# A change to a kernel

A Trainium2 kernel in raw Bass. Each change is traced through the code before it is run; then its result is given, and at the end why.

## The inputs

From the reference program:

~~~python
D_MODEL = 2048
BATCH = 1
SEQ = 256
DEPTH = 1
D_MIX = D_MODEL
D_POOL = D_MIX // 2
POOL_WINDOWS = (2, 4, 8, 16)
N_POOL_GROUPS = len(POOL_WINDOWS)
POOL_GROUP = D_POOL // N_POOL_GROUPS
D_ATTN = D_MIX - D_POOL
HEAD_DIM = 128
N_HEADS = D_ATTN // HEAD_DIM
IDX_HEADS = 16
IDX_DIM = 64
TOPK_MAX = 256
Q_BLOCK = 128
D_FF = 5632
CONV_WIDTH = 3
EPS = 1e-6
D_IN = D_POOL + 3 * D_ATTN + IDX_HEADS * IDX_DIM + IDX_DIM + IDX_HEADS
D_MIX_2 = D_MODEL
CONV_W = D_MIX_2 // 2
CONV_GROUPS = 16
GLA_HEADS = 4
GLA_DV = D_MIX_2 - CONV_W
HEAD_V = GLA_DV // GLA_HEADS
GLA_DK = GLA_DV // 2
HEAD_K = GLA_DK // GLA_HEADS
GATE_RANK = 16
GATE_TAU = 16
CHUNK = 64
CONV_K = 3
D_IN_2 = 3 * CONV_W + 2 * GLA_DK + 2 * GLA_DV + GATE_RANK
_drawn_inputs = setup_inputs
def setup_inputs(seed=0):
    out = dict(first_inputs(seed))
    for name, value in second_inputs(seed + 1).items():
        if name != "x":
            out[name + "_2"] = value
    return out
def setup_inputs(seed=0):
    import zlib
    import numpy as np
    out = dict(_drawn_inputs(seed))
    spreads = {}
    factors = {'pool_scale': 4.679,
     'q_norm_g': 8.0,
     'k_norm_g': 8.0,
     'ffn_norm_g': 4.056,
     'conv_b': 8.0,
     'b_mod_2': 4.57,
     'mix_pre_w_2': 13.27,
     'mix_post_w_2': 40.816,
     'gate_w2_2': 2.964,
     'gate_b_2': 200.0,
     'gla_norm_w_2': 200.0,
     'ffn_pre_w_2': 20.405,
     'ffn_post_w_2': 42.136}
    for name, (base, spread) in spreads.items():
        noise = np.random.default_rng([zlib.crc32(name.encode()), seed]).standard_normal(out[name].shape)
        drawn = base * np.exp(spread * noise) if base else spread * noise
        out[name] = jnp.asarray(drawn.astype(out[name].dtype))
    for name, factor in factors.items():
        out[name] = (out[name] * factor).astype(out[name].dtype)
    return out
~~~

## The kernel

This version passes the check below. Parts that the changes do not touch are left out, as marked.

~~~python
from contextlib import ExitStack
import numpy as np
import concourse.bass as bass
from concourse import mybir
F32 = mybir.dt.float32
F32R = mybir.dt.float32r
ALU = mybir.AluOpType
ACT = mybir.ActivationFunctionType
AX_X = mybir.AxisListType.X
P = 128
D = 2048
S = 256
# ... lines 13 to 19 left out
HD = 128
# ... lines 21 to 25 left out
GLA_DV = 256
# ... lines 27 to 31 left out
BLOCK = 512
KC = 4
CHUNK_EL = KC * BLOCK
HALF = CHUNK_EL // 2
RAW_SLOTS = 4
HL_SLOTS = 4
BLOCK_CHUNKS = KT // KC
# ... lines 39 to 46 left out
A_ATTN, A_FFN, A_PSC, A_MPRE, A_FPRE, A_MPOST, A_GB, A_QG, A_KG, A_GLA, A_CW = 0, 16, 32, 40, 56, 72, 88, 92, 93, 94, 96
# ... lines 48 to 119 left out
def two_blocks(nc, consts, x_in, out, w):
    with ExitStack() as ctx:
# ... lines 122 to 124 left out
        def sem(name):
            if name not in sems:
                sems[name] = ctx.enter_context(nc.semaphore(name))
            return sems[name]
        raw = sb("raw", [P, RAW_SLOTS, CHUNK_EL])
# ... lines 130 to 234 left out
        ATTEND = ((0, 0, 0, 4), (1, 0, 1, 5), (0, 1, 0, 5), (1, 1, 2, 6))
        raw_full = [sem(f"raw_full{s}") for s in range(RAW_SLOTS)]
# ... lines 237 to 255 left out
        def halved(name, i0):
            return i0 >= 0 and any(a <= i0 < b and layout == "S" for a, b, layout in RUNS[name])
        def halved_before(name, i0, blk):
            return 2 * sum(halved(n, i) for n in ("in1", "in2") if n <= name for i in range(6 if n < name else i0)) + blk
        HALVED_LOW = {"in1": 10240, "in2": 22016}
        def low_half_block(name, sub):
            return reg(HALVED_LOW[name] + BLOCK * sub, BLOCK).rearrange("p (f s) -> p f s", f=2)
        def run_pairs(eng, name, body):
            for a, b, layout in RUNS[name]:
                if b - a == 1:
                    body(a, a, 0, layout)
                else:
                    with eng.Fori(a, b) as i:
                        body(a, i, i - a, layout)
        def block_end(ph, i0, blk):
            return 2 * (ph.pairs[i0].m0 + 4 * (blk + 1))
        def blocks_before(name):
            return PH[name].pairs[0].b0
        REST = {"in1": rest1, "in2": rest2}
        BEFORE_DOWN = {"down1": PH["up1"].pairs[-1], "down2": PH["up2"].pairs[-1]}
        def down_end(name):
            return 2 * (PH[name].m0 + FT)
        block = ctx.enter_context(nc.Block())
        @block.sync
        def _(sp):
            def slot_free(n, r=0, stride=16):
                if n < RAW_SLOTS:
                    return
                kind, at = ORDER[n - RAW_SLOTS]
                if kind == "g":
                    sp.wait_ge(lo_ready, 2 * (at + 1) + r * stride)
                else:
                    sp.wait_ge(mod_step, at + 1 + r * UNIT_OPS)
# ... lines 289 to 309 stand in the diff
                sp.dma_start(raw[:, n % RAW_SLOTS, :], src).then_inc(raw_full[n % RAW_SLOTS], 16)
            def pairs(name, wt, column, step=0, beside=None):
                ph = PH[name]
                def body(i0, i, r, layout):
                    pair = ph.pairs[i0]
                    for n, kind, at in pair_items(pair):
                        if kind == "g":
                            blk, c = divmod(at - pair.m0, 4)
                            k0 = K_ORDER[name][c] * KC * P
                            src = wt[k0:k0 + KC * P, bass.ds(settled(column(i0, blk) + step * r), BLOCK)]
                            slot_free(n, r)
                            if layout == "S":
                                k0, n0 = c % 2 * 2 * KC * P, column(i0, blk) + S * (c // 2)
                                sp.dma_start(raw[:, n % RAW_SLOTS, :].rearrange("p (k n) -> p k n", k=2 * KC),
                                             wt[k0:k0 + 2 * KC * P, n0:n0 + S].rearrange("(k p) n -> p k n", p=P)).then_inc(
                                                 raw_full[n % RAW_SLOTS], 16)
                                continue
                            load_columns(n, src)
                            if beside and n in beside:
                                beside[n]()
                        else:
                            load_mod(n, at % 4, pair.unit, r)
                run_pairs(sp, name, body)
            def down(name, wt):
                ph = PH[name]
                def load(n, kt, r):
                    src = wt[bass.ds(settled(kt * P), P), :]
                    slot_free(n, r)
                    sp.dma_start(raw[:, n % RAW_SLOTS, :], src).then_inc(raw_full[n % RAW_SLOTS], 16)
                for j in range(4):
                    load(ph.n0 + j, j, 0)
                with sp.Fori(0, (FT - 4) // DOWN_BODY) as r:
# ... lines 342 to 346 left out
            def load_rest(name, wt, c0, cols):
                with nc.allow_non_contiguous_dma(reason="the last few columns of w_in"):
                    sp.dma_start(REST[name].rearrange("p (k n) -> p k n", k=KT),
                                 wt[:, c0:c0 + cols].rearrange("(k p) n -> p k n", p=P)).then_inc(sem(f"rest_{name}"), 16)
            def load_parameters():
# ... lines 352 to 365 left out
                for dst, src in loads:
                    sp.dma_start(dst, src).then_inc(sem("second_params"), 16)
                load_rest("in1", w["w_in"], IN1_REST, IDX_REST)
                sp.dma_start(c_row[:], w["c_2"].rearrange("(o d) -> o d", o=1).partition_broadcast(P)).then_inc(sem("c_loaded"), 16)
            def load_pool():
                sp.wait_ge(w_used, 2 * (PH["in1"].rest + 1))
                sp.dma_start(pool_w, w["pool_w"].rearrange("g (c p) d -> p g c d", p=P)).then_inc(sem("pool_w_loaded"), 16)
            loads = [(con[:, 0:C_LVL], consts[:, 0:C_LVL]),
                     (stage[A_ATTN:A_ATTN + KT, 0, :], w["attn_norm_g"].rearrange("(r p) -> r p", p=P))]
            assert len(loads) == N_FIRST
            for dst, src in loads:
                sp.dma_start(dst, src).then_inc(sem("first_params"), 16)
            pairs("in1", w["w_in"], lambda i, blk: IN1_STARTS[i] + BLOCK * blk, beside={RAW_SLOTS - 1: load_parameters, PH["in1"].pairs[2].n0 + 7: load_pool})
            pairs("out1", w["w_out"], lambda i, blk: 1024 * i + BLOCK * blk)
            pairs("up1", w["w_up"], lambda i, blk: BLOCK * i + F * blk, BLOCK)
            sp.wait_ge(sem("pv_done"), 4)
            sp.dma_start(gate_w2, w["gate_w2_2"]).then_inc(sem("gate_loaded"), 16)
            load_rest("in2", w["w_in_2"], IN2_REST, GATE_RANK)
            down("down1", w["w_down"])
            pairs("in2", w["w_in_2"], lambda i, blk: IN2_STARTS[i] + BLOCK * blk)
            pairs("out2", w["w_out_2"], lambda i, blk: 1024 * i + BLOCK * blk)
            pairs("up2", w["w_up_2"], lambda i, blk: BLOCK * i + F * blk, BLOCK)
            down("down2", w["w_down_2"])
            for t in range(TT):
                for n in range(4):
                    cols = slice(BLOCK * n, BLOCK * (n + 1))
                    sp.wait_ge(sem("x_out"), 4 * t + n + 1)
                    sp.dma_start(out[t * P:(t + 1) * P, cols], x[:, t, cols]).then_inc(sem("stored"), 16)
            sp.wait_ge(sem("stored"), 16 * 4 * TT)
        @block.scalar
        def _(act):
            seq = [0]
            def link(ins):
                seq[0] += 1
                ins.then_inc(sem("act_step"), 1)
# ... lines 401 to 409 stand in the diff
                nc.scalar.activation(w_hi[:, hh % HL_SLOTS, :], raw[:, n % RAW_SLOTS, half * HALF:(half + 1) * HALF], ACT.Copy).then_inc(hi_ready, 1)
            def rest_rounds(name, cols):
                act.wait_ge(sem(f"rest_{name}"), 16)
                n_el = KT * cols // 2
                for half in range(2):
                    hh = 2 * PH[name].rest + half
                    act.wait_ge(w_used, hh - HL_SLOTS + 1)
                    nc.scalar.activation(w_hi[:, hh % HL_SLOTS, 0:n_el], REST[name][:, half * n_el:(half + 1) * n_el],
                                         ACT.Copy).then_inc(hi_ready, 1)
            def lead(name, halves=range(4)):
                for h in halves:
                    round_half(PH[name].m0 + h // 2, h % 2)
            def pairs(name, epi, narrow=0, between=None):
                ph = PH[name]
                def body(i0, i, r, layout):
                    pair = ph.pairs[i0]
                    for c in range(8):
                        if i0 > 0 or c >= {"in1": 4, "in2": 3}.get(name, 2):
                            for half in range(2):
                                round_half(pair.m0 + c, half, r, raw_stride(pair))
                        if c == 1 and halved(name, i0 - 1):
                            low_out_halved(name, i0 - 1, 1, 1)
                        elif c == 1 and i0 > 0:
                            epi(ph, 1, i0 - 1, i - 1, r)
                        if layout == "S" and c in (3, 5, 7):
                            low_out_halved(name, i0, c // 7, c // 2 % 2 == 0)
                        elif c == 5:
                            epi(ph, 0, i0, i, r)
                        if between:
                            between(8 * i0 + c)
                    if narrow and i0 == 0:
                        rest_rounds(name, narrow)
                run_pairs(act, name, body)
            def low_out_halved(name, i0, blk, sub):
                sub = int(sub)
                pair, n = PH[name].pairs[i0], halved_before(name, i0, blk)
                act.wait_ge(w_used, 2 * (pair.m0 + 4 * blk + 2 * (sub + 1)))
                if n:
                    act.wait_ge(sem("halved_first"), n) if sub == 0 else act.wait_ge(epi_done, pair.b0 + blk)
                nc.scalar.activation(low_half_block(name, sub), main(sub).rearrange("p (f l s) -> p f l s", f=2, l=2)[:, :, 1, :],
                                     ACT.Copy).then_inc(sem("halved_low"), 1)
            def last_epi(name, epi):
                i = RUNS[name][-1][1] - 1
                low_out_halved(name, i, 1, 1) if halved(name, i) else epi(PH[name], 1, i, i, 0)
            flat = xt.rearrange("p k s -> p (k s)")
            def square(src, at, total):
                n = src.shape[-1]
                return nc.scalar.activation(flat[:, at:at + n], src, ACT.Square, accum_out=sm(total))
            def square_of_x(p, t, j, cols):
                square(x[:, t, cols], D * t + cols.start, N_SS + 8 * p + 4 * t + j).then_inc(sem(f"sq{p}{t}"), 1)
            def deviation(p, t):
                act.wait_ge(sem("ss_ready"), 2 * p + t + 1)
                nc.scalar.activation(sm(SD + 2 * p + t), sm(SS + 2 * p + t), ACT.Sqrt, bias=sm(EPS_AT), scale=1.0 / D).then_inc(sem("sd_ready"), 1)
            def post_deviation(n):
                act.wait_ge(sem("post_ss"), n + 1)
                nc.scalar.activation(sm(P_SD + n), sm(P_RSTD + n), ACT.Sqrt, bias=sm(EPS_AT), scale=1.0 / D).then_inc(sem("post_sd"), 1)
            def normed_part(p, c):
                act.wait_ge(sem("rstd_ready"), 2 * p + 2)
                cols = slice(BLOCK * c, BLOCK * (c + 1))
# ... lines 469 to 478 stand in the diff
                lead(name, (1,))
                for k in range(1, KT // 2):
                    act.wait_ge(sem("turned"), k + 1)
                    for kk in range(2):
                        kt = 2 * k + kk
                        nc.scalar.activation(xt[:, kt, :], turn_bank(0, k)[:, S * kk:S * (kk + 1)], ACT.Copy,
                                             scale=gain[:, kt:kt + 1]).then_inc(sem("xt_rest"), 1)
                    act.wait_ge(sem("xt_rest"), 2 * k)
                    nc.scalar.activation(a_raw[:, 2 * k:2 * k + 2, 0, :], xt[:, 2 * k:2 * k + 2, :], ACT.Copy).then_inc(act_hi, 1)
                    if k > 1:
                        lead(name, (k,))
            def scaled_hi(k):
                act.wait_ge(sem("xt_scaled"), k + 1)
                nc.scalar.activation(a_hi[:, 2 * k:2 * k + 2, :], xt[:, 2 * k:2 * k + 2, :], ACT.Copy).then_inc(act_hi, 1)
            def norm(p, name, scale, shift=None):
                def evict(k):
                    act.wait_ge(sem("turned"), 8 * p + k + 1)
                    for kk in range(2):
                        kt = 2 * k + kk
                        ins = nc.scalar.activation(xt[:, kt, :], turn_bank(p, k)[:, S * kk:S * (kk + 1)], ACT.Identity,
                                                   bias=shift[:, kt:kt + 1], scale=scale[:, kt:kt + 1])
                    ins.then_inc(sem("xt_act"), 1)
                    act.wait_ge(sem("xt_act"), 4 * (p - 2) + k // 2 + 1)
                normed_part(p, 1)
                for k in range(KT // 2):
                    if shift is None:
                        act.wait_ge(sem("turned"), 8 * p + k + 1)
                        for kk in range(2):
                            kt = 2 * k + kk
                            ins = nc.scalar.activation(a_hi[:, kt, :], turn_bank(p, k)[:, S * kk:S * (kk + 1)], ACT.Copy,
                                                       scale=scale[:, kt:kt + 1])
                    elif k == 0:
# ... lines 511 to 526 left out
            def split_mixed(src, kts):
                for k in kts:
                    at = 2 * (k % 4)
                    nc.scalar.activation(a_hi[:, 2 * k:2 * k + 2, :], src[:, at:at + 2, :], ACT.Copy).then_inc(act_hi, 1)
# ... lines 531 to 545 left out
            def last_tap(q, ph, blk, i0, i, r, tiles):
                layer = q + 1
                dst = (c_gate, c_val)[blk]
# ... lines 549 to 553 left out
                for f in tiles:
                    tap = col[:, last, bass.ds(4 * i + f + FT * blk, 1)]
                    bias = col[:, 3, bass.ds(4 * i + f + FT * blk, 1)] if layer == 1 else 0.0
                    nc.scalar.activation(dst[:, f, :], up_sum[blk][:, f, :], ACT.Identity, bias=bias,
# ... lines 558 to 634 left out
            def qk_out(n):
                dst, wcol = ((kT, colA(A_KG)), (qT, colA(A_QG)))[n // 4]
                b, t = divmod(n % 4, 2)
                act.wait_ge(sem("qk_turned"), n + 1)
                nc.scalar.activation(dst[:, 4 * b:4 * b + 4, t * P:(t + 1) * P], side(n % 4).rearrange("p (h s) -> p h s", h=4),
# ... lines 640 to 648 left out
            def attn_out(n):
                t, hg, b, _ = ATTEND[n]
# ... lines 651 to 719 left out
            def block_sums(at):
                if at in (7, 11, 15):
                    j = (at - 7) // 4
                    act.wait_ge(epi_done, blocks_before("out1") + j + 1)
                    for t in range(TT):
                        square_of_x(1, t, j, slice(BLOCK * j, BLOCK * (j + 1)))
# ... lines 726 to 729 left out
            square_of_x(1, 0, 3, slice(3 * BLOCK, D))
# ... lines 731 to 733 left out
            square_of_x(1, 1, 3, slice(3 * BLOCK, D))
# ... lines 735 to 739 left out
            for t in range(TT):
                for n in range(4):
                    act.wait_ge(sem("x2_new"), 4 * t + n + 1)
                    square_of_x(2, t, n, slice(BLOCK * n, BLOCK * (n + 1)))
# ... lines 744 to 819 left out
            for t in range(TT):
# ... lines 821 to 825 left out
                for n in range(4):
                    act.wait_ge(sem("x3_new"), 4 * t + n + 1)
                    square_of_x(3, t, n, slice(BLOCK * n, BLOCK * (n + 1)))
# ... lines 829 to 851 left out
        def _(dve):
# ... lines 853 to 858 left out
            def low_half(m, half, r=0):
                n, hh = RAW_OF[m], 2 * m + half
                dve.wait_ge(hi_ready, hh + 1 + r * 16)
                v.tensor_tensor(w_lo[:, hh % HL_SLOTS, :], raw[:, n % RAW_SLOTS, half * HALF:(half + 1) * HALF],
                                w_hi[:, hh % HL_SLOTS, :].bitcast(F32), ALU.subtract).then_inc(lo_ready, 1)
            def rest_lows(name, cols):
                n_el = KT * cols // 2
# ... lines 866 to 873 left out
            def mod_chunk(k, r):
                n, c = RAW_OF_MOD[k], k % 4
                dve.wait_ge(raw_full[n % RAW_SLOTS], 16 * (n // RAW_SLOTS + 1) + r * 48)
                rows = raw[:, n % RAW_SLOTS, :]
# ... lines 878 to 926 left out
            def normed(p, t, cols):
                v.tensor_scalar(hn[:, t, cols], x[:, t, cols], sm(RSTD + 2 * p + t), None, ALU.mult).then_inc(sem("hn_dve"), 1)
            HALVES = (slice(0, D // 2), slice(D // 2, D))
            def normed_block(p, c):
                normed(p, 1, slice(BLOCK * c, BLOCK * (c + 1)))
# ... lines 932 to 978 left out
            def split_mixed(name, src, kts, done):
                for n, k in enumerate(kts):
                    at = 2 * (k % 4)
                    dve.wait_ge(act_hi, 8 * FILL[name] + done + n + 1)
                    v.tensor_tensor(a_lo[:, 2 * k:2 * k + 2, :], src[:, at:at + 2, :], a_hi[:, 2 * k:2 * k + 2, :].bitcast(F32),
# ... lines 984 to 1002 left out
            def tap(q, ph, blk, i0, i, r, j):
                row = ((4, 5), (7, 8))[q][j]
                shift = 2 - j
                dst = (c_gate, c_val)[blk]
                n = q * 22 + 2 * i0 + blk
                dve.wait_ge(sem("conv_first" if j else "conv_second"), 4 * n + 4 + 8 * r)
                for f in range(4):
                    ins = v.scalar_tensor_tensor(
                        out=dst[:, f, shift:], in0=up_sum[blk][:, f, 0:S - shift], scalar=col[:, row, bass.ds(4 * i + f + FT * blk, 1)],
                        in1=dst[:, f, shift:], op0=ALU.mult, op1=ALU.add)
                    if j:
                        ins.then_inc(sem("conv_second"), 1)
                    elif f == 3:
# ... lines 1016 to 1042 left out
                            if h == 6 and due:
                                tap(q, *ended, 1)
                        if between:
                            between(8 * i0 + c)
                run_pairs(dve, name, body)
            def down(name, q, up_name):
                ph, up_ph = PH[name], PH[up_name]
                def split_g(j, kt, r):
                    dve.wait_ge(sem("g_hi"), FT * q + j + 1 + DOWN_BODY * r)
                    v.tensor_tensor(a_lo[:, j % 4, :], g[:, bass.ds(kt, 1), :].rearrange("p f s -> p (f s)"),
                                    a_hi[:, j % 4, :].bitcast(F32), ALU.subtract).then_inc(sem("g_split"), 1)
                for j in range(4):
                    split_g(j, j, 0)
                lead(name, range(3))
                up_add(q, up_ph, 1, 10, 10, 0)
                lead(name, range(3, 4))
                tap(q, up_ph, 0, 10, 10, 0, 0)
                for half in range(2):
                    low_half(ph.m0 + 2, half)
                tap(q, up_ph, 1, 10, 10, 0, 1)
                for half in range(2):
                    low_half(ph.m0 + 3, half)
                tap(q, up_ph, 1, 10, 10, 0, 0)
                gated(q, up_ph, 10, 10, 0)
                with dve.Fori(0, (FT - 4) // DOWN_BODY) as r:
                    for n, kind, at in down_items(ph):
                        if kind == "m":
                            mod_chunk(at, r)
                            continue
                        split_g(at - ph.m0, r * DOWN_BODY + (at - ph.m0), r)
                        for half in range(2):
                            low_half(at, half, r)
# ... lines 1075 to 1081 stand in the diff
                first = slice(0, BLOCK)
                dve.wait_ge(sem("turned"), 1)
                for kt in range(2):
                    v.tensor_scalar(xt[:, kt, :], turn_bank(0, 0)[:, S * kt:S * (kt + 1)], gain[:, kt:kt + 1], None,
                                    ALU.mult).then_inc(sem("xt_first"), 1)
                dve.wait_ge(sem("w_first"), 1)
                v.tensor_tensor(w_lo[:, 0, first], raw[:, 0, first], w_hi[:, 0, first].bitcast(F32), ALU.subtract)
                dve.wait_ge(sem("first_hi"), 1)
                v.tensor_tensor(a_raw[:, 0, 1, :], xt[:, 0, :], a_raw[:, 0, 0, :].bitcast(F32), ALU.subtract).then_inc(sem("first_ready"), 1)
                dve.wait_ge(hi_ready, 1)
                v.tensor_tensor(w_lo[:, 0, BLOCK:HALF], raw[:, 0, BLOCK:HALF], w_hi[:, 0, BLOCK:HALF].bitcast(F32),
                                ALU.subtract).then_inc(lo_ready, 1)
                dve.wait_ge(act_hi, 1)
                v.tensor_tensor(a_raw[:, 1, 1, :], xt[:, 1, :], a_raw[:, 1, 0, :].bitcast(F32), ALU.subtract).then_inc(act_ready, 1)
                lead(name, (1,))
                for k in range(1, KT // 2):
                    dve.wait_ge(act_hi, k + 1)
                    v.tensor_tensor(a_raw[:, 2 * k:2 * k + 2, 1, :], xt[:, 2 * k:2 * k + 2, :], a_raw[:, 2 * k:2 * k + 2, 0, :].bitcast(F32),
                                    ALU.subtract).then_inc(act_ready, 1)
                    if k > 1:
                        lead(name, (k,))
                    for n in ((), (), (0, 1), (2, 3), (4,), (5,), (6,), (7,))[k]:
                        square_of_x(n)
                for t in range(TT):
                    mean_square(0, t)
            def rstd_diagonal(t):
                reciprocal(0, t)
                v.tensor_scalar(rstd_diag[:, t, :], ident, sm(RSTD + t), None, ALU.mult).then_inc(sem("diag_ready"), 1)
            def scaled(k):
                dve.wait_ge(sem("rstd_out"), 1)
                v.tensor_tensor(xt[:, 2 * k:2 * k + 2, :], xt[:, 2 * k:2 * k + 2, :], rstd_row.unsqueeze(1).to_broadcast([P, 2, S]),
                                ALU.mult).then_inc(sem("xt_scaled"), 1)
# ... lines 1114 to 1175 left out
            def mixer1(at):
# ... lines 1177 to 1208 left out
                if at in (19, 26):
                    n = (at - 19) // 7
                    dve.wait_ge(sem("qk_sq"), n + 1)
                    src = (kT, qT)[n].rearrange("p h s -> p (h s)").rearrange("p (n d) -> p n d", d=HD)
                    ss = sm(QK_SS + 16 * n, 16)
                    link(v.tensor_reduce(ss, src, AX_X, ALU.add))
# ... lines 1215 to 1233 left out
            cols = slice(3 * BLOCK, D)
            dve.wait_ge(sem("out1_first"), 1)
            v.tensor_tensor(x[:, 0, cols], main(1)[:, 0:BLOCK], x[:, 0, cols], ALU.add).then_inc(sem("x1_new"), 1)
# ... lines 1237 to 1241 left out
            v.tensor_tensor(x[:, 1, cols], main(1)[:, BLOCK:2 * BLOCK], x[:, 1, cols], ALU.add).then_inc(epi_done, 1)
# ... lines 1243 to 1252 left out
            def add_down(t, n):
# ... lines 1254 to 1257 left out
                cols, at = slice(BLOCK * n, BLOCK * (n + 1)), D * t + BLOCK * n
                v.tensor_tensor(x[:, t, cols], ps[:, at:at + BLOCK], x[:, t, cols], ALU.add).then_inc(sem("x2_new"), 1)
# ... lines 1260 to 1412 left out
            def gated_out(t, j, blk):
                cols = slice(BLOCK * j, BLOCK * (j + 1))
                return v.tensor_tensor(y[:, t, cols], main(blk)[:, BLOCK * t:BLOCK * (t + 1)], g_row[:, cols], ALU.mult)
# ... lines 1416 to 1427 left out
            def add_gated(t, n, c):
                cols = slice(BLOCK * c, BLOCK * (c + 1))
                return v.scalar_tensor_tensor(out=x[:, t, cols], in0=y[:, t, cols], scalar=sm(P_RSTD + n), in1=x[:, t, cols],
# ... lines 1431 to 1460 left out
            for t in range(TT):
                for n in range(4):
# ... lines 1463 to 1465 left out
                    cols, at = slice(BLOCK * n, BLOCK * (n + 1)), D * t + BLOCK * n
                    v.tensor_tensor(y[:, t, cols], ps[:, at:at + BLOCK], g_row[:, cols], ALU.mult).then_inc(sem("y_gated"), 1)
# ... lines 1468 to 1472 left out
        def _(pool):
# ... lines 1474 to 1508 left out
        def _(pe):
            mmul = nc.tensor.matmul
            def three(dst, lhs_hi, lhs_lo, rhs_hi, rhs_lo, start, stop):
                mmul(dst, lhs_hi, rhs_hi, start=start, stop=False, skip_group_check=True)
                mmul(dst, lhs_hi, rhs_lo, start=False, stop=False, skip_group_check=True)
                return mmul(dst, lhs_lo, rhs_hi, start=False, stop=stop, skip_group_check=True)
            def rest(name, cols):
                a = a_raw if name == "in1" else a_hl
                for half in range(2):
                    hh = 2 * PH[name].rest + half
                    pe.wait_ge(lo_ready, hh + 1)
                    for kk in range(KT // 2):
                        kt = KT // 2 * half + kk
                        wc = slice(kk * cols, (kk + 1) * cols)
                        mm = three(side(0)[0:cols, 0:S], w_hi[:, hh % HL_SLOTS, wc], w_lo[:, hh % HL_SLOTS, wc], a[:, kt, 0, :],
                                   a[:, kt, 1, :], kt == 0, kt == KT - 1)
                    mm.then_inc(w_used, 1)
            def half_T(dst, hh, kts, first, last, tiles=range(TT), a=None):
                for kk, kt in enumerate(kts):
                    hi, lo = (a_hi[:, kt, :], a_lo[:, kt, :]) if a is None else (a[:, kk, 0, :], a[:, kk, 1, :])
                    for t in tiles:
                        tok = slice(t * P, (t + 1) * P)
                        wc = slice(kk * BLOCK, (kk + 1) * BLOCK)
                        mm = three(dst[:, t * BLOCK:(t + 1) * BLOCK], hi[:, tok], lo[:, tok],
# ... lines 1533 to 1535 left out
            def half_W(dst, hh, kts, first, last):
                a = a_hl if hh >= 16 else a_raw
                for kk, kt in enumerate(kts):
# ... lines 1539 to 1542 left out
                    for ft in range(4):
                        wc = slice(kk * BLOCK + ft * P, kk * BLOCK + (ft + 1) * P)
                        mm = three(dst[:, ft * S:(ft + 1) * S], w_hi[:, hh % HL_SLOTS, wc], w_lo[:, hh % HL_SLOTS, wc],
                                   a[:, kt, 0, :], a[:, kt, 1, :], first and kk == 0 and ft % 2 == 0, last and kk == len(kts) - 1)
                return mm
            def half_M(dst, hh, kts, first, last, r):
                def columns(kk, ft):
                    return slice(kk * BLOCK + ft * P, kk * BLOCK + (ft + 1) * P)
                def rounded():
                    for kk, kt in enumerate(kts):
                        for ft in range(4):
                            mm = mmul(dst[:, BLOCK * ft:BLOCK * (ft + 1)], w_hi[:, hh % HL_SLOTS, columns(kk, ft)],
# ... lines 1555 to 1557 left out
                def remaining():
                    pe.wait_ge(lo_ready, hh + 1 + 16 * r)
                    for kk, kt in enumerate(kts):
                        for ft in range(4):
                            mm = mmul(dst[:, BLOCK * ft + S:BLOCK * (ft + 1)], w_lo[:, hh % HL_SLOTS, columns(kk, ft)], a_hi[:, kt, :],
# ... lines 1563 to 1569 left out
            def half_S(dst, hh, kts, first, last):
                def columns(kk, ft):
                    return slice(kk * S + ft * P, kk * S + (ft + 1) * P)
                def rounded():
                    for kk, kt in enumerate(kts):
                        for ft in range(2):
                            mm = mmul(dst[:, BLOCK * ft:BLOCK * (ft + 1)], w_hi[:, hh % HL_SLOTS, columns(kk, ft)],
                                      a_hl[:, kt, :, :].rearrange("p l s -> p (l s)"), start=first and kk == 0,
                                      stop=last and kk == len(kts) - 1, skip_group_check=True)
                    return mm
                def remaining():
                    pe.wait_ge(lo_ready, hh + 1)
                    for kk, kt in enumerate(kts):
                        for ft in range(2):
                            mm = mmul(dst[:, BLOCK * ft + S:BLOCK * (ft + 1)], w_lo[:, hh % HL_SLOTS, columns(kk, ft)], a_hi[:, kt, :],
                                      start=False, stop=False, skip_group_check=True)
                    return mm
                if hh % 2 == 0:
                    rounded()
                    return remaining()
                remaining()
                return rounded()
            def by_tokens(name, pair):
                for t in range(TT):
                    for c in (2, 3):
                        for half in range(2):
                            hh = 2 * (pair.m0 + 4 + c) + half
                            if t == 0:
                                pe.wait_ge(lo_ready, hh + 1)
                            kts = [KC * K_ORDER[name][c] + 2 * half + kk for kk in range(2)]
                            mm = half_T(main(1), hh, kts, False, c == 3 and half == 1, (t,))
                            if t == 1:
# ... lines 1602 to 1608 stand in the diff
                def body(i0, i, r, layout):
                    pair = ph.pairs[i0]
                    for blk in range(2):
                        b = pair.b0 + blk
                        if layout == "M":
                            n = summed + 2 * i0 + blk
                            if i0 == 0:
                                pe.wait_ge(epi_done, pair.b0)
                            else:
                                pe.wait_ge(sem("up_summed"), n - 1 + 2 * r)
                        elif b >= 2:
                            pe.wait_ge(epi_done, b - 1 + 2 * r)
                        if layout == "T" and blk == 0 and (halved(name, i0 - 1) or i0 == 0 and name == "out2"):
                            pe.wait_ge(sem("halved_first"), halved_before("in2" if name == "out2" else name, 6 if name == "out2" else i0, 0))
                        if layout == "S" and halved_before(name, i0, blk):
                            pe.wait_ge(sem("halved_first"), halved_before(name, i0, blk))
                        tail = name in ("out1", "out2") and i0 == 1 and blk == 1
                        for c in range(2 if tail else BLOCK_CHUNKS):
                            for half in range(2):
                                hh = 2 * (pair.m0 + 4 * blk + c) + half
                                if hh:
                                    pe.wait_ge(hi_ready if layout in ("M", "S") and half == 0 else lo_ready, hh + 1 + 16 * r)
                                if hh and blk == 0 and (i0 == 0 or name == "in1" and i0 == 1):
                                    pe.wait_ge(act_ready, 8 * (f + i0) + 2 * c + half + 1)
                                kts = [KC * K_ORDER[name][c] + 2 * half + kk for kk in range(2)]
                                begin, end = c + half == 0, c == BLOCK_CHUNKS - 1 and half == 1
                                if layout == "S":
                                    if c == 2 and half == 0:
                                        pe.wait_ge(epi_done, b)
                                    kts = [2 * KC * (c % 2) + KC * half + kk for kk in range(KC)]
                                    mm = half_S(main(c // 2), hh, kts, c % 2 + half == 0, c % 2 + half == 2)
                                elif layout == "M":
                                    mm = half_M(quad(blk), hh, kts, begin, end, r)
                                elif name == "out2" and begin:
# ... lines 1643 to 1646 left out
                                if norm is not None and i0 == 0 and blk == 0 and c < 2:
                                    for k in LATE[norm][2 * c + half]:
                                        if norm == 0:
                                            turn_x(k)
# ... lines 1651 to 1660 left out
            def down(name, q):
                ph = PH[name]
                def half_down(j, half, r, tiles=range(TT)):
                    hh = 2 * (ph.m0 + j) + half
                    pe.wait_ge(lo_ready, hh + 1 + 16 * r)
                    for t in tiles:
                        for n in range(2):
                            at = t * D + half * HALF + n * BLOCK
                            tok = slice(t * P, (t + 1) * P)
                            wc = slice(n * BLOCK, (n + 1) * BLOCK)
# ... lines 1671 to 1686 left out
                for j in range(2, 4):
                    both(j, 0)
                with pe.Fori(0, (FT - 4) // DOWN_BODY - 1) as r:
                    for j in range(4, 4 + DOWN_BODY):
                        both(j, r)
                for j in range(FT - DOWN_BODY, FT - 2):
                    both(j, 0)
                last = range(FT - 2, FT)
                for t in range(TT):
                    tok = slice(t * P, (t + 1) * P)
                    for n in range(4):
                        bank = ps[:, t * D + n * BLOCK:t * D + (n + 1) * BLOCK]
                        wc = slice(n % 2 * BLOCK, (n % 2 + 1) * BLOCK)
                        for j in last:
                            slot = (2 * (ph.m0 + j) + n // 2) % HL_SLOTS
                            end = j == FT - 1
                            if t == 0 and n == 0:
                                pe.wait_ge(sem("g_split"), FT * q + j + 1)
                            if t == 0 and n % 2 == 0:
                                pe.wait_ge(lo_ready, 2 * (ph.m0 + j) + n // 2 + 1)
                            mm = mmul(bank, a_hi[:, j % 4, tok], w_hi[:, slot, wc], start=False, stop=False, skip_group_check=True)
                            if t == 1 and n in (1, 3) and end:
                                mm.then_inc(w_used, 1)
                            mm = mmul(bank, a_hi[:, j % 4, tok], w_lo[:, slot, wc], start=False, stop=False, skip_group_check=True)
                            if t == 1 and n == 3 and end:
                                mm.then_inc(w_used, 1)
                            mm = mmul(bank, a_lo[:, j % 4, tok], w_hi[:, slot, wc], start=False, stop=end, skip_group_check=True)
                        if t == 1 and n == 3:
                            mm.then_inc(w_used, 1)
                        else:
                            mm.then_inc(sem(f"{name}_bank"), 1)
            def keep_busy(n):
# ... lines 1719 to 1725 stand in the diff
                    for kk in range(2):
                        at = S * kk + P * t
                        mm = nc.tensor.transpose(turn_bank(0, k)[:, at:at + P], x[:, t, (2 * k + kk) * P:(2 * k + kk + 1) * P], ident)
                mm.then_inc(sem("turned"), 1)
            def turn(p, t, ks):
                for k in ks:
                    if t == 0:
                        pe.wait_ge(sem("hn_dve"), 4 * (p - 1) + (3 if p == 3 and k > 3 else k // 4 + 1))
                        if turned_there(p, k) >= 0:
                            pe.wait_ge(act_ready, 8 * (0, 3, 4, 6)[p] + turned_there(p, k) + 1)
                        if p == 2 and 2 <= k < 6:
                            pe.wait_ge(sem("x2_new"), 6 if k < 4 else 8)
                    elif k // 2 % 2:
                        pe.wait_ge(sem("hn_act"), 2 * (p - 1) + k // 4 + 1)
                    else:
                        pe.wait_ge(sem("hn_dve"), 4 * (p - 1) + (4 if k > 3 else 2 if p == 3 else 3))
                    for kk in range(2):
                        at = S * kk + P * t
                        mm = nc.tensor.transpose(turn_bank(p, k)[:, at:at + P], hn[:, t, (2 * k + kk) * P:(2 * k + kk + 1) * P], ident)
                    if t == 1:
# ... lines 1746 to 1758 stand in the diff
                    mm = mmul(side(3)[:, t * P:(t + 1) * P], ones, rstd_diag[:, t, :], start=True, stop=True, skip_group_check=True)
                mm.then_inc(sem("rstd_spread"), 1)
            def turn_columns():
                pe.wait_ge(sem("second_params"), 16 * N_SECOND)
                pe.wait_ge(act_ready, 8)
                for n in range(9):
                    at = SIDE + P * n
                    mm = nc.tensor.transpose(ps[:, at:at + rows[n]], stage[0:rows[n], n, :], ident[0:rows[n], 0:rows[n]])
                mm.then_inc(sem("cols_turned"), 1)
            def index_scores(n):
                t, b = divmod(n, 8)
                K = P * (t + 1)
                if n >= 4:
                    pe.wait_ge(sem("relu_ready"), n - 3)
                for j in range(2):
                    h = 4 * (b // 2) + b % 2 + 2 * j
                    half = slice(IDX_DIM * (h % 2), IDX_DIM * (h % 2 + 1))
                    mm = mmul(side(n % 4)[:, S * j:S * j + K], zw(0)[half, h // 2, t * P:(t + 1) * P], kidxT[half, 0:K],
                              start=True, stop=True, skip_group_check=True)
                mm.then_inc(sem("is_done"), 1)
            def qk_turn(n):
                b, t = divmod(n % 4, 2)
                pe.wait_ge(sem("qk_normed"), n // 4 + 1)
                pe.wait_ge(sem("relu_ready"), 16)
                if n >= 4:
                    pe.wait_ge(sem("qkT_ready"), n - 3)
                for h in range(4):
                    at = t * 512 + h * HD
                    mm = nc.tensor.transpose(side(n % 4)[:, h * P:(h + 1) * P], z[:, 2 + 2 * (n // 4) + b, at:at + HD], ident)
                mm.then_inc(sem("qk_turned"), 1)
            def scores(u):
                t, h0, nh, K = attention_unit(u)
# ... lines 1791 to 1872 left out
            keep_busy(2)
            turn(1, 1, range(4))
            keep_busy(3)
# ... lines 1876 to 1878 left out
            keep_busy(3)
            turn(2, 1, range(4))
            keep_busy(3)
            def vv(t, h):
                return z[:, 2 + h // 2, 512 * t + GLA_DV * (h % 2):512 * t + GLA_DV * (h % 2 + 1)]
            def level_scores(n):
# ... lines 1885 to 1892 left out
                for h in range(GLA_HEADS):
# ... lines 1894 to 1897 left out
                    for t in range(TT):
                        tok = slice(t * P, (t + 1) * P)
# ... lines 1900 to 1907 left out
            def mixer2(at):
# ... lines 1909 to 1919 left out
                if at == 37:
                    pe.wait_ge(sem("lvl_sum"), len(LEVELS))
                    sc = reg(A5, 1024).rearrange("p (h t i) -> p h t i", h=GLA_HEADS, t=TT)
                    for t in range(TT):
                        for h in range(GLA_HEADS):
                            dst = side(2 * t, 1024)[:, GLA_DV * h:GLA_DV * (h + 1)]
                            mm = mmul(dst, sc[:, h, t, :], vv(t, h), start=True, stop=t == 0, skip_group_check=True)
                            if t == 1:
                                mm = mmul(dst, cross[:, h, :], vv(0, h), start=False, stop=True, skip_group_check=True)
# ... lines 1929 to 1939 left out
            keep_busy(11)
            turn(3, 0, range(4))
            turn(3, 1, range(4))
            keep_busy(3)
# ... lines 1944 to 1948 left out
def kernel(**inputs):
# ... lines 1950 to 1957 left out
    x_in = dram("in_x", x.reshape(S, D))
# ... lines 1959 to 1968 left out
    two_blocks(nc, consts, x_in, out, w)
    r = run_bass_kernel_spmd(nc, [arrays], core_ids=[0])
    return r.results[0]["out_x"].reshape(x.shape)
~~~

## The check

Each version is built for the chip and then run in the instruction-level simulator with its race detector on. The run must end, and the outputs must be finite and agree with the reference within bounds. A version can fail by a data race, a semaphore race, a deadlock, NaN or inf, wrong values, a read of memory that it has not written, or a refusal by the build. The simulator fills memory that was never written with NaN and refuses most reads of bytes that still belong to an earlier tile.

## Change 1, to the kernel above

~~~diff
--- before.py
+++ after.py
@@ -289,21 +289,24 @@
             def settled(value):
                 return value if type(value) is int else sp.snap(value)
             def load_columns(n, src):
-                if n == 0:
-                    dst = raw[:, 0, :].rearrange("p (k n) -> p k n", k=KC)
+                if n < 2:
+                    dst = raw[:, n, :].rearrange("p (k n) -> p k n", k=KC)
                     src = src.rearrange("(k p) n -> p k n", p=P)
-                    load_x(0)
-                    sp.dma_start(dst[:, 0:2, :], src[:, 0:2, :]).then_inc(sem("first_half"), 16)
-                    load_x(1)
-                    sp.dma_start(dst[:, 2:4, :], src[:, 2:4, :]).then_inc(raw_full[0], 16)
+                    load_x(2 * n)
+                    for kk in ((0, 1), (1, 2)) if n == 0 else ((0, 2),):
+                        sp.dma_start(dst[:, slice(*kk), :], src[:, slice(*kk), :]).then_inc(sem(f"half_loaded{n}"), 16)
+                    load_x(2 * n + 1)
+                    sp.dma_start(dst[:, 2:4, :], src[:, 2:4, :]).then_inc(raw_full[n], 16)
+                    if n == 1:
+                        load_x(4)
                     return
                 sp.dma_start(raw[:, n % RAW_SLOTS, :].rearrange("p (k n) -> p k n", k=KC),
                              src.rearrange("(k p) n -> p k n", p=P)).then_inc(raw_full[n % RAW_SLOTS], 16)
-                if n in (1, 2):
-                    load_x(n + 1)
-            def load_x(j):
-                cols = slice(BLOCK * j, BLOCK * (j + 1))
-                sp.dma_start(x[:, :, cols], x_in.rearrange("(t p) d -> p t d", p=P)[:, :, cols]).then_inc(sem(f"x_loaded{j}"), 16)
+                if n == 2:
+                    load_x(5)
+            def load_x(i):
+                cols = slice(S * i, S * (i + 1)) if i < 4 else slice(BLOCK * (i - 2), BLOCK * (i - 1))
+                sp.dma_start(x[:, :, cols], x_in.rearrange("(t p) d -> p t d", p=P)[:, :, cols]).then_inc(sem(f"x_loaded{i}"), 16)
             def load_mod(n, c, unit, r):
                 src = w["w_mod_2"][bass.ds(settled(unit * BLOCK + c * P + r * BLOCK), P), :]
                 slot_free(n, r)
@@ -401,9 +404,9 @@
                 act.wait_ge(sem("act_step"), seq[0])
             def round_half(m, half, r=0, raw_add=0):
                 n, hh = RAW_OF[m], 2 * m + half
-                if hh == 0:
-                    act.wait_ge(sem("first_half"), 16)
-                elif half == 0 or hh == 1:
+                if hh == 2:
+                    act.wait_ge(sem("half_loaded1"), 16)
+                elif half == 0 or hh in (1, 3):
                     act.wait_ge(raw_full[n % RAW_SLOTS], 16 * (n // RAW_SLOTS + 1) + r * raw_add)
                 if hh >= HL_SLOTS:
                     act.wait_ge(w_used, hh - HL_SLOTS + 1 + r * 16)
@@ -469,10 +472,11 @@
                 nc.scalar.activation(hn[:, 1, cols], x[:, 1, cols], ACT.Copy, scale=sm(RSTD + 2 * p + 1)).then_inc(sem("hn_act"), 1)
             def fill_first(name, gain):
                 first = slice(0, BLOCK)
-                act.wait_ge(sem("first_half"), 16)
+                act.wait_ge(sem("half_loaded0"), 16)
                 nc.scalar.activation(w_hi[:, 0, first], raw[:, 0, first], ACT.Copy).then_inc(sem("w_first"), 1)
                 act.wait_ge(sem("xt_first"), 1)
                 nc.scalar.activation(a_raw[:, 0, 0, :], xt[:, 0, :], ACT.Copy).then_inc(sem("first_hi"), 1)
+                act.wait_ge(sem("half_loaded0"), 32)
                 nc.scalar.activation(w_hi[:, 0, BLOCK:HALF], raw[:, 0, BLOCK:HALF], ACT.Copy).then_inc(hi_ready, 1)
                 act.wait_ge(sem("xt_first"), 2)
                 nc.scalar.activation(a_raw[:, 1, 0, :], xt[:, 1, :], ACT.Copy).then_inc(act_hi, 1)
@@ -1075,7 +1079,8 @@
             def square_of_x(n):
                 j, t = divmod(n, TT)
                 cols = slice(BLOCK * j, BLOCK * (j + 1))
-                dve.wait_ge(sem(f"x_loaded{j}"), 16)
+                for i in ((0, 1), (2, 3), (4,), (5,))[j]:
+                    dve.wait_ge(sem(f"x_loaded{i}"), 16)
                 v.scalar_tensor_tensor(out=reg(BLOCK * n, BLOCK), in0=x[:, t, cols], scalar=1.0, in1=x[:, t, cols], op0=ALU.mult,
                                        op1=ALU.mult, accum_out=sm(N_SS + 4 * t + j)).then_inc(sem(f"sq0{t}"), 1)
             def fill_first(name, gain):
@@ -1602,7 +1607,7 @@
                                 mm.then_inc(w_used, 1)
                     if t == 0:
                         mm.then_inc(sem(f"{name}_first"), 1)
-            LATE = (((), (4, 5), (), (6, 7)), ((4,), (5,), (6,), (7,))) + (((), (4, 5), (6,), (7,)),) * 2
+            LATE = (((2,), (3, 4), (), (5, 6, 7)), ((4,), (5,), (6,), (7,))) + (((), (4, 5), (6,), (7,)),) * 2
             def pairs(name, narrow=0, between=None, summed=None, norm=None):
                 ph = PH[name]
                 f = FILL[name]
@@ -1719,7 +1724,7 @@
                 for _ in range(n):
                     mmul(main(0)[:, 512:768], ident, con[:, 0:256], start=True, stop=True, skip_group_check=True)
             def turn_x(k):
-                pe.wait_ge(sem(f"x_loaded{k // 2}"), 16)
+                pe.wait_ge(sem(f"x_loaded{k if k < 4 else k // 2 + 2}"), 16)
                 if k >= 6:
                     pe.wait_ge(act_ready, k - 5)
                 for t in range(TT):
@@ -1746,13 +1751,14 @@
                         mm.then_inc(sem("turned"), 1)
             rows = [A_ROWS, B_ROWS] + [CONV_ROWS] * 7
             pe.wait_ge(sem("blank"), 1)
-            for _ in range(12):
+            for _ in range(3):
                 mmul(main(0)[:, 512:768], reg(0, P), reg(0, S), start=True, stop=True, skip_group_check=True)
             pe.wait_ge(sem("first_params"), 16 * N_FIRST)
             nc.tensor.transpose(main(0)[:, 0:KT], stage[0:KT, 0, :], ident[0:KT, 0:KT]).then_inc(sem("cols_turned"), 1)
-            for k in range(4):
-                turn_x(k)
             keep_busy(2)
+            turn_x(0)
+            keep_busy(2)
+            turn_x(1)
             def spread_rstd():
                 pe.wait_ge(sem("diag_ready"), TT)
                 for t in range(TT):
~~~

### Trace

1. The hunks in the diff's order.
 - `load_columns`: chunks n = 0 and n = 1 are now both split. Semaphore `first_half` becomes `half_loaded0` and `half_loaded1`. The destinations are `raw` slots 0 and 1.
 - `load_x`: six pieces, `x_loaded0..5`. Pieces 0–3 are 256 columns and pieces 4–5 are 512.
 - `round_half`: hh 2 waits on `half_loaded1`, and hh 3 waits on `raw_full[1]`.
 - ACT `fill_first`: waits `half_loaded0` at 16, then at 32.
 - DVE `square_of_x`: waits on the new x pieces.
 - `LATE[0]`: k = 2..7 are now turned inside the first matmul rounds.
 - `turn_x`: the new semaphore index.
 - PE prologue: 3 warm-up matmuls instead of 12, and only `turn_x(0)` and `turn_x(1)`, each after `keep_busy(2)`.

2. Loads, run by hand. At n = 0, `slot_free` returns because n < 4. The issue order on SP is `load_x(0)`, `dst[:, 0:1, :]` (+16 on `half_loaded0`), `dst[:, 1:2, :]` (+16 on `half_loaded0`), `load_x(1)`, `dst[:, 2:4, :]` (+16 on `raw_full[0]`). At n = 1: `load_x(2)`, `dst[:, 0:2, :]` (+16 on `half_loaded1`), `load_x(3)`, `dst[:, 2:4, :]` (+16 on `raw_full[1]`), `load_x(4)`. At n = 2 the whole chunk is loaded, then `load_x(5)`. Column coverage of x: 0–255, 256–511, 512–767, 768–1023, then i = 4 gives 1024–1535 and i = 5 gives 1536–2047. Every column is written once. The destination and source slices have equal shapes, [128, 1, 512] or [128, 2, 512].

3. Question: what does the wait at 16 on `half_loaded0` prove? Its reader is ACT: `act.wait_ge(sem("half_loaded0"), 16)` followed by `w_hi[:, 0, first]` from `raw[:, 0, first]`, elements 0–511, which only the kk = (0, 1) DMA writes. SP has no wait between that DMA and the kk = (1, 2) DMA, so both are in flight on one semaphore.
 Each has 128 partitions, so each spreads over 16 engines and each engine posts its own +1. Eight increments from the first and eight from the second already reach 16. The Trainium skill's DMA page names this case: two DMAs in flight sharing one semaphore let the lower threshold pass before the first has landed. It also says that completion on an HWDGE queue is not FIFO. Issue order on SP therefore closes nothing.

4. Another line might still order it. Before that wait, `fill_first` has only the definition of `first`, and no earlier wait on the first DMA is printed in this function. The later `act.wait_ge(sem("half_loaded0"), 32)` covers both DMAs, but it comes after the read of elements 0–511. DVE's `w_lo[:, 0, first]` hangs on `w_first`, which that ACT instruction raises, so it inherits the same weakness. The old code used `first_half` for one DMA and `raw_full[0]` for the other, so each threshold had one source. The wait at 16 is now a wait that different increments can meet.

5. Other shared semaphores, for comparison. `first_params` and `second_params` are waited on at their totals, and `stored` at 16 * 4 * TT. `raw_full[s]` gets its next increment only after `slot_free`. `half_loaded1` has one DMA and one threshold, and each `x_loaded{i}` has one DMA. The fault is confined to `half_loaded0`.

6. `round_half` indices. hh = 0 no longer has its own branch; it would fall to `raw_full[0]`, which is safe and stricter. `fill_first` makes hh 0 itself, and `lead(name, (1,))` starts at h = 1, so hh 1 waits `raw_full[0]` ≥ 16 for elements 1024–2047. hh 2 (elements 0–1023 of slot 1) waits `half_loaded1` and hh 3 waits `raw_full[1]`. Both match their writers. DVE's `low_half` follows `hi_ready`, and so follows ACT's waits.

7. Question: can the later turns deadlock? Up front `turned` reaches 2. Taking identity `K_ORDER` for in1 (its definition is unseen) and turns after each half's matmuls:
 - hh 1 needs `act_ready` ≥ 2, which is k = 1, already turned.
 - After hh 0, k = 2 is turned; hh 2 needs 3, which is k = 2.
 - After hh 1, k = 3 and 4 are turned; hh 3 needs 4, which is k = 3.
 - hh 4 needs 5, which is k = 4.
 - After hh 3, k = 5, 6, 7 are turned; hh 5, 6 and 7 need 6, 7 and 8.
 
 ACT at k = 4 rounds hh 4, needing `w_used` ≥ 1 from hh 0. At k = 7 it needs 4, from hh 3. No cycle appears on the printed lines.

8. Bank reuse: `turn_x(6)` waits `act_ready` ≥ 1 and `turn_x(7)` waits ≥ 2, so the readers of turns 0 and 1 have finished. The definition of `turn_bank` is left out. Whether banks 2 and 3 avoid `main(0)` cannot be read directly, though the k − 5 wait implies a rotation of six banks, and turns 4 to 7 already ran beside that accumulation.

9. `turn_x(k)` reads columns 256k to 256k + 255. For k = 0..3 it waits `x_loaded{k}`; k = 4, 5 wait piece 4 and k = 6, 7 wait piece 5. `square_of_x` with j = 0 waits pieces 0 and 1, j = 1 pieces 2 and 3, j = 2 piece 4, j = 3 piece 5. All bytes are covered.

10. The PE prologue: `keep_busy` reads `ident` and `con` after `first_params` is waited on at its total, and writes `main(0)[:, 512:768]`, away from the transposed columns at 0:KT. Fewer warm-ups remove only matmuls; the `blank` wait stays.

11. Ranking. The only fault that follows from printed lines is the intermediate wait on `half_loaded0`. It is met at the start of the kernel, and a semaphore check would see two unordered DMA increments able to meet one wait. The unordered read of `raw` is its consequence, so the semaphore race should be reported first. What remains uncertain is whether the check treats DMAs of one queue as ordered.

Verdict before the run: it fails with a semaphore race (chance of passing: 13 in 100).

### Result

The version failed with a semaphore race.

~~~text
SemaphoreRace: Activation (I-1124) waits for semaphore $113 half_loaded0 >= 16, which can be met by SP (I-55) (incremented it to 16) and also by SP (I-56) (incremented it to 32): on hardware the wait may pass after either.
~~~

## Trying a fix

Step 3 found this. I-1124 is ACT's wait `half_loaded0 >= 16`; I-55 and I-56 are SP's `(0, 1)` and `(1, 2)` DMAs. The repair gives the first DMA its own semaphore, keeping the early start on 512 elements; waiting for 32 would lose that. No printed sibling shares the slip.

~~~diff
--- before.py
+++ after.py
@@ -295,5 +295,6 @@
                     load_x(2 * n)
                     for kk in ((0, 1), (1, 2)) if n == 0 else ((0, 2),):
-                        sp.dma_start(dst[:, slice(*kk), :], src[:, slice(*kk), :]).then_inc(sem(f"half_loaded{n}"), 16)
+                        sp.dma_start(dst[:, slice(*kk), :], src[:, slice(*kk), :]).then_inc(
+                            sem("quarter_loaded" if kk == (0, 1) else f"half_loaded{n}"), 16)
                     load_x(2 * n + 1)
                     sp.dma_start(dst[:, 2:4, :], src[:, 2:4, :]).then_inc(raw_full[n], 16)
@@ -473,9 +474,9 @@
             def fill_first(name, gain):
                 first = slice(0, BLOCK)
-                act.wait_ge(sem("half_loaded0"), 16)
+                act.wait_ge(sem("quarter_loaded"), 16)
                 nc.scalar.activation(w_hi[:, 0, first], raw[:, 0, first], ACT.Copy).then_inc(sem("w_first"), 1)
                 act.wait_ge(sem("xt_first"), 1)
                 nc.scalar.activation(a_raw[:, 0, 0, :], xt[:, 0, :], ACT.Copy).then_inc(sem("first_hi"), 1)
-                act.wait_ge(sem("half_loaded0"), 32)
+                act.wait_ge(sem("half_loaded0"), 16)
                 nc.scalar.activation(w_hi[:, 0, BLOCK:HALF], raw[:, 0, BLOCK:HALF], ACT.Copy).then_inc(hi_ready, 1)
                 act.wait_ge(sem("xt_first"), 2)
~~~

`quarter_loaded` and `half_loaded0` now each get one DMA's 16 increments and one wait at 16. ACT passes the first before reading elements 0 to 511 and the second before 512 to 1023, and DVE follows ACT. One more semaphore is taken; the total is not printed. The later turns and the unseen `turn_bank` could still hide a fault, but steps 7 and 8 found no cycle or clash there, so a pass is likely. Chance of passing: 85 in 100.

The patched version passed the check.

The pass confirms that `quarter_loaded` and `half_loaded0`, each with one DMA and a wait at 16, remove the reported race; the patched version was not run on a chip. The patch cures the fault. SP gains no wait, so both DMAs still overlap and ACT still starts on the first 512 elements. It gives up nothing of the change but takes one more semaphore. The later turns passed along with it; no run tested them alone.

## Why change 1 failed

An increment that a wait does not count, but that could help to meet it in place of those it counts, is safe only when it is ordered after the wait, or after the increments that the wait counted. The second DMA's increments are ordered after neither. The Trainium skill's DMA page supplies the ground: DMAs on one queue need not complete in issue order, and each engine posts its own +1.

Before the change, `first_half` and `raw_full[0]` each stood for one DMA.

By that page a chip could be harmed: ACT could round stale bytes into `w_hi`, and DVE, released by `w_first`, could subtract from stale `raw`. Not run.

The trace in hindsight. The trace's forecast was right; steps 3 and 4 decided it and hold. Step 6's fall to `raw_full[0]` for hh = 0 never arises, because `fill_first` makes hh 0 with its own waits and never calls `round_half` for it. Step 7 rested on the unseen `K_ORDER`, step 8 on the unseen `turn_bank`. The result settles step 11's doubt, whether DMAs of one queue count as ordered: for a wait on a semaphore that both increment, issue order alone does not order them. The pass of the patched version, which keeps the new turns, shows in the simulator that the doubts in steps 7 and 8 were harmless there.

To carry over. When a DMA is split into pieces so that a consumer can start on the first, check every wait that is to stand for one piece alone. Give that piece its own semaphore, or order the increments of the other pieces after the wait or after the increments that it counts. Pieces in flight together may share a semaphore that is waited on only at their total; a lower threshold on it does not identify the piece that landed.
